# A change to a kernel

A Trainium2 kernel in raw Bass. Each change is traced through the code before it is run; then its result is given, and at the end why.

## The inputs

From the reference program:

~~~python
D_MODEL = 1024
BATCH = 1
SEQ = 512
DEPTH = 1
D_FF = 2816
ROPE_THETA = 10000.0
NORM_EPS = 1e-6
Q_BLOCK = 128
H_A = 8
Q_LORA = 384
KV_LORA = 256
D_NOPE = 64
D_ROPE_A = 32
D_V_A = 64
H_IDX = 8
D_IDX = 32
TOPK_MAX = 256
DIL_PAIRS = ((128, 1), (512, 4), (2048, 16))
N_GROUPS_B = 3
H_B = 4
D_HEAD_B = 64
N_MOD = 9
COLS = (Q_LORA, KV_LORA, D_ROPE_A, D_IDX, H_IDX, 3 * N_GROUPS_B * H_B * D_HEAD_B, 2 * D_MODEL)
D_IN = sum(COLS)
WIDTH_A = H_A * D_V_A
WIDTH_B = H_B * D_HEAD_B
D_MIX = D_MODEL
EPS = 1e-6
MLA_HEADS = 8
MLA_QK_NOPE = 64
MLA_QK_ROPE = 32
MLA_QK_DIM = MLA_QK_NOPE + MLA_QK_ROPE
MLA_V_DIM = 64
MLA_Q_RANK = 256
MLA_KV_RANK = 128
MLA_WIDTH = MLA_HEADS * MLA_V_DIM
ATTN_BLOCK = 128
RET_HEADS = 8
RET_HEAD_DIM = 64
RET_WIDTH = RET_HEADS * RET_HEAD_DIM
RET_CHUNK = 128
IN_SPLITS = (
    MLA_Q_RANK,
    MLA_KV_RANK,
    MLA_QK_ROPE,
    RET_WIDTH, RET_WIDTH, RET_WIDTH, RET_WIDTH,
)
IN_COLS = sum(IN_SPLITS)
PEER_HEADS = 8
PEER_N_KEYS = 128
def setup_inputs(seed=0):
    out = dict(first_inputs(seed))
    for name, value in second_inputs(seed + 1).items():
        if name != "x":
            out[name + "_2"] = value
    return out
def setup_inputs(seed=0):
    import zlib
    import numpy as np
    out = dict(_drawn_inputs(seed))
    spreads = {}
    factors = {'g_pre_ffn2': 2.712,
     'g_post_ffn2': 3.287,
     'g_q_norm_2': 8.0,
     'g_kv_norm_2': 5.061,
     'g_ret_norm_2': 18.271,
     'g_final_2': 7.821,
     'g_norm2_2': 5.245}
    for name, (base, spread) in spreads.items():
        noise = np.random.default_rng([zlib.crc32(name.encode()), seed]).standard_normal(out[name].shape)
        drawn = base * np.exp(spread * noise) if base else spread * noise
        out[name] = __import__('jax').numpy.asarray(drawn.astype(out[name].dtype))
    for name, factor in factors.items():
        out[name] = (out[name] * factor).astype(out[name].dtype)
    return out
~~~

## The kernel

This version passes the check below. Parts that the changes do not touch are left out, as marked.

~~~python
from contextlib import ExitStack
import numpy as np
import concourse.bass as bass
from concourse import mybir
F32 = mybir.dt.float32
F32R = mybir.dt.float32r
I32 = mybir.dt.int32
U32 = mybir.dt.uint32
ALU = mybir.AluOpType
ACT = mybir.ActivationFunctionType
AX = mybir.AxisListType
P = 128
S = 512
# ... lines 14 to 41 left out
PH, NKEY, KH, PK = 8, 128, 128, 16
# ... lines 43 to 97 left out
    def __init__(self, eng, sem, n=0):
        self.eng, self.sem, self.n = eng, sem, n
# ... lines 100 to 106 left out
class Bufs:
# ... lines 108 to 110 left out
    def sem(self, name):
        self.sems.append(self.nc.alloc_semaphore(name))
        return self.sems[-1]
    def split_pair(self, own, name, chunks):
        return [own.enter_context(self.nc.sbuf_tensor(f"{name}_{part}", [P, chunks, S], F32R)) for part in ("hi", "lo")]
    def load_early(self, sp, srcs, j=1):
# ... lines 117 to 133 left out
class WeightStream:
    def __init__(self, nc, b, own, tag, raw):
        self.nc, self.raw = nc, raw
        self.first = None
        self.before, self.dmas_before = 0, 0
# ... lines 139 to 141 left out
        self.hi = own.enter_context(nc.sbuf_tensor(f"{tag}_w_hi", [P, 2, SLOT], F32R))
        self.lo = own.enter_context(nc.sbuf_tensor(f"{tag}_w_lo", [P, 2, SLOT], F32R))
# ... lines 144 to 147 left out
    def load(self, sp, n, j, srcs, first=False):
# ... lines 149 to 164 left out
    def rest_early(self, dve):
        dve.wait_ge(self.hi_done, 1)
        self.nc.vector.tensor_tensor(self.lo[:, 0, :], self.early, self.hi[:, 0, :], ALU.subtract).then_inc(self.lo_done, 1)
    def rest(self, dve, n, j, width=SLOT):
        dve.wait_ge(self.hi_done, n + 1)
        self.nc.vector.tensor_tensor(self.lo[:, j, 0:width], self.raw[:, j, 0:width], self.hi[:, j, 0:width],
                                     ALU.subtract).then_inc(self.lo_done, 1)
# ... lines 172 to 176 left out
def add_chunk(nc, b, dve, w, acc, c_at, part, before, terms=DC, arrivals=()):
    for k in range(terms):
        c = b.silu_c[:, c_at + k:c_at + k + 1]
        for at, sem in arrivals:
# ... lines 181 to 196 left out
def stage_start(nc, b, d, h_hi, h_lo, ws, wg, wu):
# ... lines 198 to 200 left out
    with ExitStack() as own:
        def sb(name, shape, dt=F32):
            return own.enter_context(nc.sbuf_tensor(name, shape, dt))
# ... lines 204 to 260 left out
        with nc.Block() as block:
# ... lines 262 to 359 left out
            def _(dve):
# ... lines 361 to 404 left out
                nc.vector.tensor_tensor(ws.lo[:, 0, 0:DC * P], ws.raw[:, 0, 0:DC * P], ws.hi[:, 0, 0:DC * P],
                                        ALU.subtract).then_inc(gate_lo, 1)
# ... lines 407 to 411 left out
                def low(k):
                    dve.wait_ge(hi_done, k + 1)
                    nc.vector.tensor_tensor(h_lo[:, k, :], b.feat[:, k, :], h_hi[:, k, :], ALU.subtract).then_inc(lo_done, 1)
# ... lines 415 to 425 left out
                nc.vector.tensor_tensor(ws.lo[:, 0, DC * P:SLOT], ws.raw[:, 0, DC * P:SLOT], ws.hi[:, 0, DC * P:SLOT],
                                        ALU.subtract).then_inc(ws.lo_done, 1)
# ... lines 428 to 448 left out
    def load(self, sp, c, j, first=False):
# ... lines 450 to 548 left out
def stage_norm_close(nc, b, tag, scale_at, shift_at, h_hi, h_lo, post_row, ws, load_second, chunks, tiles=None):
# ... lines 550 to 557 left out
    with nc.Block() as block:
# ... lines 559 to 579 left out
        def _(dve):
            def low(k):
                dve.wait_ge(hi_done, k + 1)
                nc.vector.tensor_tensor(h_lo[:, k, :], b.feat[:, k, :], h_hi[:, k, :], ALU.subtract).then_inc(lo_done, 1)
# ... lines 584 to 624 left out
def stage_norm_queries(nc, b, tag, scale_at, shift_at, h, keep_tokens, src, raw, u_hi, u_lo, also):
# ... lines 626 to 640 left out
    with nc.Block() as block:
# ... lines 642 to 646 left out
        def _(pool):
            pool.wait_ge(second_hi, 1)
            pool.wait_ge(lo_done, DC)
            nc.gpsimd.tensor_tensor(u_lo[:, 1, :, :], raw, u_hi[:, 1, :, :], ALU.subtract)
        @block.scalar
        def _(act):
            act.wait_ge(b.early_in, early_count)
            nc.scalar.activation(u_hi[:, 0, :, :], early, ACT.Copy).then_inc(first_hi, 1)
# ... lines 655 to 665 left out
            nc.scalar.activation(u_hi[:, 1, :, :], raw, ACT.Copy).then_inc(second_hi, 1)
# ... lines 667 to 670 left out
        def _(dve):
            def low(k):
                dve.wait_ge(hi_done, k + 1)
                nc.vector.tensor_tensor(h_lo[:, k, :], b.feat[:, k, :], h_hi[:, k, :], ALU.subtract).then_inc(lo_done, 1)
# ... lines 675 to 679 left out
            nc.vector.tensor_tensor(u_lo[:, 0, :, :], early, u_hi[:, 0, :, :], ALU.subtract).then_inc(first_lo, 1)
# ... lines 681 to 691 left out
        def _(pe):
# ... lines 693 to 701 left out
            for k in range(DC):
# ... lines 703 to 706 left out
                split_products(nc, b.ps[:, 0, :], (u_hi[:, 0, k, :], u_lo[:, 0, k, :]), (h_hi[:, k, :], h_lo[:, k, :]), k == 0,
# ... lines 708 to 714 left out
def stage_split(nc, b, tag, src, y, ws, next_jobs):
# ... lines 716 to 718 left out
    LAST = DC // 2 - 1
    w = next_jobs[0][0].shape[-1]
    with nc.Block() as block:
# ... lines 722 to 734 left out
        def _(dve):
            for k in range(DC // 2):
                at = slice(k * w, (k + 1) * w)
                dve.wait_ge(*((ws.hi_done, 1) if k == LAST else (part_hi, k + 1)))
                nc.vector.tensor_tensor(ws.lo[:, 0, at], ws.early[:, at], ws.hi[:, 0, at],
                                        ALU.subtract).then_inc(ws.lo_done if k == LAST else part_lo, 1)
            for k in range(DC // 2):
                dve.wait_ge(hi_done, k + 1)
                nc.vector.tensor_tensor(y[1][:, k, :], src[:, k, :], y[0][:, k, :], ALU.subtract)
# ... lines 744 to 752 left out
def gate_up_slot(ws, sp, n, j, wg, wu, at, first=False):
    cols = bass.ds(at, P)
    ws.load(sp, n, j, [(0, DC, wg[:, :, cols]), (DC * P, DC, wu[:, :, cols])], first)
def stage_swiglu(nc, b, tag, wg, wu, w_down, h_hi, h_lo, ws, late, post_row, early):
# ... lines 757 to 762 left out
    with ExitStack() as own:
# ... lines 764 to 782 left out
        with nc.Block() as block:
# ... lines 784 to 861 left out
            def _(dve):
                for part in range(2):
                    base, c0, n = slots[part], firsts[part], counts[part]
                    def chunk(i, j, first=False, last=False, beside=True):
# ... lines 866 to 874 left out
                        nc.vector.tensor_tensor(gu_lo[:, i * 2 + j, :], gu[:, j, :], gu_hi[:, i * 2 + j, :],
                                                ALU.subtract).then_inc(gu_lo_done, 1)
# ... lines 877 to 1021 left out
def stage_project(nc, b, tag, jobs, weights, ropes=(), copies=(), beside=None, acts=(0, 2)):
    slots, w, w_in = 2, weights.w, weights.w_in
    with ExitStack() as own:
        tmp = own.enter_context(nc.sbuf_tensor(f"{tag}_tmp", [P, 4, 256], F32))
        multiplied = b.sem(f"{tag}_multiplied")
        def rope(dve, q):
# ... lines 1028 to 1040 left out
            nc.vector.tensor_tensor(x1, part(0), part(1), ALU.subtract)
# ... lines 1042 to 1125 left out
def stage_project_split(nc, b, tag, jobs, ws, add_row=None, ropes=(), norms=(), norms_after=0, multiplied_slots=0,
                        post_row=None, early=None):
    HALF = DC // 2
    with ExitStack() as own:
# ... lines 1130 to 1149 left out
        def rope(dve, q):
# ... lines 1151 to 1162 left out
            nc.vector.tensor_tensor(x1, tmp(0), tmp(1), ALU.subtract)
# ... lines 1164 to 1313 left out
    NB = 8
# ... lines 1315 to 1535 left out
def stage_gated_up(nc, b, d, parts, h, o_a, o_b, z, ws, next_jobs, first_in):
# ... lines 1537 to 1540 left out
    with ExitStack() as own:
# ... lines 1542 to 1557 left out
        with nc.Block() as block:
# ... lines 1559 to 1633 left out
            def _(dve):
                dve.wait_ge(first_hi, 1)
                nc.vector.tensor_tensor(ws.lo[:, 0, 0:DC * P], raw_first, ws.hi[:, 0, 0:DC * P],
                                        ALU.subtract).then_inc(first_lo, 1)
                for n, (src, hi, lo) in enumerate(chunks):
                    dve.wait_ge(split_hi, n + 1)
                    nc.vector.tensor_tensor(lo, src, hi, ALU.subtract).then_inc(split_lo, 1)
                    if n == DC - 1:
                        dve.wait_ge(ws.hi_done, 1)
                        nc.vector.tensor_tensor(ws.lo[:, 0, DC * P:2 * DC * P], raw_second[:, :], ws.hi[:, 0, DC * P:2 * DC * P],
                                                ALU.subtract).then_inc(ws.lo_done, 1)
                ws.rest(dve, 1, 1, (KA + KB) * P)
                for m in range(DC):
                    j = m % 2
                    if m + 1 < DC:
                        dve.wait_ge(half_hi, m + 1)
                        nc.vector.tensor_tensor(ws.lo[:, 0, 0:DC * P], ws.raw[:, 0, 0:DC * P], ws.hi[:, 0, 0:DC * P],
                                                ALU.subtract).then_inc(half_lo, 1)
                        dve.wait_ge(ws.hi_done, 2 * m + 3)
                        nc.vector.tensor_tensor(ws.lo[:, 0, DC * P:SLOT], ws.raw[:, 0, DC * P:SLOT], ws.hi[:, 0, DC * P:SLOT],
                                                ALU.subtract).then_inc(ws.lo_done, 1)
# ... lines 1655 to 1669 left out
                nc.vector.tensor_tensor(z[1][:, DC - 1, :], z_m, z[0][:, DC - 1, :], ALU.subtract).then_inc(z_done, 1)
                job_rest(ws, dve, next_jobs, 1)
            @block.gpsimd
            def _(pool):
                for m in range(DC - 1):
# ... lines 1675 to 1679 left out
                    nc.gpsimd.tensor_tensor(z[1][:, m, :], z_m, z[0][:, m, :], ALU.subtract).then_inc(z_done, 1)
# ... lines 1681 to 1819 left out
def stage_peer(nc, b, d, h, out, more_hots, u_hi, u_lo, sub_keys, sub_in):
    G = 2 * PH
# ... lines 1822 to 1825 left out
    NB = NKEY
    BATCH = 4
    PER_TILE = P // BATCH
# ... lines 1829 to 1839 left out
    FIRST = 10
    LAST = 6
    EVERY = (2, 2, 4)
    AHEAD = FIRST + sum(PER_TILE // e for e in EVERY) + LAST
# ... lines 1844 to 1847 left out
    ROUNDED = 2
# ... lines 1849 to 1860 left out
    feat = b.feat[:, :, :].rearrange("p a n -> p (a n)")
    u_raw = feat.rearrange("p (j o k c) -> p j o k c", j=2, o=2, k=DC)
# ... lines 1863 to 1868 left out
    def own_steps():
        units = [5 if AHEAD + c < NB else 2 for c in range(NB - 6)] + [0] * 6
# ... lines 1871 to 1885 left out
    with ExitStack() as own:
        def sb(name, shape, dt=F32):
            return own.enter_context(nc.sbuf_tensor(name, shape, dt))
        s = sb("peer_s", [P, TT, G, NKEY])
# ... lines 1890 to 1893 left out
        hots = [x.rearrange("p (o t k) -> p o t k", o=2, t=BATCH) for x in hots]
        w_hi, w_lo = (sb(f"expert_w_{part}", [P, 2, TD], F32R) for part in ("hi", "lo"))
        v_hi, v_lo = (sb(f"expert_v_{part}", [P, 2, D], F32R) for part in ("hi", "lo"))
        stage = [x[:, 0:NB * CHUNK].rearrange("p (k t) -> p k t", t=CHUNK)
                 for x in (rows4, b.x[:, :, :].rearrange("p a n -> p (a n)"))]
        top = sb("peer_top", [P, G, PK])
        top_i = sb("peer_top_i", [P, G, PK], U32)
        cand = sb("peer_cand", [P, HS, PK, PK])
        hot = cand
        best = sb("peer_best", [P, PH, PK])
        pos = sb("peer_pos", [P, PH, PK], U32)
        part_f = sb("peer_part_f", [P, 2, PH, PK])
        lists = sb("peer_lists", [P, 2, 3, NE])
        lists_t = sb("peer_lists_t", [P, ND, 3, P])
        sums = sb("peer_sums", [P, 2 * PH])
        near_gates = [sb("expert_near_gates", [P, NEAR_AT[1] * QUAD * CHUNK])[:, :], b.const("decay_mask"),
                      b.sin[:, :, :].rearrange("p a n -> p (a n)")]
        near_gates = [x.rearrange("p (c q t) -> p c q t", q=QUAD, t=CHUNK) for x in near_gates]
        expert = sb("expert", [P, NE], U32)
        dots = sb("peer_dots", [P, NE])
        act_w = sb("peer_act_w", [P, NE])
        keys = sb("peer_key_numbers", [P, NKEY])
        gate_banks = (0, 1, 2, 5)
        keys_ps = b.ps[:, 4, 3 * P:4 * P]
        spare = b.ps[:, 3, :]
        iota_ps = spare[:, 0:PK]
        top_ps = spare[:, PK:PK + 2 * HS * PK].rearrange("p (g k) -> p g k", k=PK)
        top_f = spare[:, 128:128 + 2 * HS * PK].rearrange("p (g k) -> p g k", k=PK)
        part_i = spare[:, 192:192 + 2 * HS * PK].bitcast(U32).rearrange("p (a h k) -> p a h k", a=2, k=PK)
        best_ps = spare[:, 256:256 + HS].unsqueeze(2)
        inverse_ps = spare[:, 260:260 + PH]
        sub_up = b.sem("peer_sub_keys_turned")
        sub_out = b.sem("peer_sub_keys_out")
        q_up = b.sem("peer_q_up")
        q_out = b.sem("peer_q_out")
        s_up = b.sem("peer_s_up")
        s_out = b.sem("peer_s_out")
        dots_kept = [b.sem(f"expert_dots_kept{k}") for k in range(NS)]
        dots_back = [b.sem(f"expert_dots_back{k}") for k in range(NS)]
        chain = b.sem("peer_route_chain")
        routed = b.sem("peer_routed")
        x_kept = b.sem("residual_kept")
        x_back = b.sem("residual_back")
        keys_in = b.sem("peer_key_numbers_in")
        keys_up = b.sem("peer_key_numbers_up")
        exp_done = b.sem("peer_exp_done")
        listed = b.sem("peer_listed")
        list_up = b.sem("peer_list_turned")
        list_out = b.sem("peer_list_out")
        first_hot = b.sem("peer_first_hot")
        second_hot = b.sem("peer_second_hot")
        gate_up = b.sem("peer_gate_up")
        gate_out = b.sem("peer_gate_out")
        gate_kept = [b.sem(f"peer_gate_kept{j}") for j in range(2)]
        gate_near = b.sem("peer_gate_near")
        gate_in = [b.sem(f"peer_gate_in{j}") for j in range(2)]
# ... lines 1950 to 1955 stand in the diff
        dot_up = b.sem("expert_dot_up")
        gelu_done = b.sem("expert_gelu_done")
        weighed = b.sem("expert_weighed")
        w_hi_done = b.sem("expert_w_hi_done")
        w_lo_done = b.sem("expert_w_lo_done")
        y_up = b.sem("expert_y_up")
        row_in = [b.sem(f"own_row_in{r}") for r in range(RING)]
        row_used = b.sem("own_row_used")
        own_gelu = b.sem("own_gelu")
        y_whole = [b.sem(f"expert_y_whole{i}") for i in range(ND)]
        final_chain = b.sem("final_chain")
        added = b.sem("final_added")
        squares = b.sem("final_squares")
        rooted = b.sem("final_rooted")
        ready = b.sem("final_ready")
        stored = b.sem("final_stored")
        dst = out.rearrange("a (i p) n -> p (a i) n", p=P)
# ... lines 1973 to 1985 stand in the diff
                    if c >= 4:
                        sp.wait_ge(v_lo_done, c - 2)
                    sp.dma_start(v_raw[j], v_blocks[(KEPT + c) % NB // 2]).then_inc(v_in[j], 16)
                def load_gates(q):
                    if q >= NEAR + 2:
                        sp.wait_ge(weighed, (q - 1) * QUAD)
                    sp.dma_start(gates_in[:, q % 2, :, :, :].rearrange("p c q t -> p c (q t)"),
                                 kept_gates[(KEPT // QUAD + q) % (NB // QUAD)]).then_inc(gate_in[q % 2], 16)
                def keep_dots(a):
                    sp.wait_ge(gelu_done, a + 1)
                    sp.dma_start(kept_dots[a], slots[a % NS]).then_inc(dots_kept[a % NS], 16)
                def load_dots(a):
                    v = NB + a
                    sp.wait_ge(w_lo_done, v - NS - KEPT + 1)
                    sp.dma_start(slots[v % NS], kept_dots[a]).then_inc(dots_back[v % NS], 16)
                load_q(1)
                at, n = CONSTS["keys"]
                sp.dma_start(keys[:, :], d["const_pack"][:, at:at + n]).then_inc(keys_in, 16)
                for p in range(2, PH):
                    load_q(p)
                load_u(0)
                sp.dma_start(kept_x, b.x[:, :, :]).then_inc(x_kept, 16)
                load_u(2)
                for a in range(0, AHEAD, 2):
                    for k in (a, a + 1):
                        if k < KEPT:
                            keep_dots(k)
                    if a == AHEAD - LAST:
                        sp.wait_ge(routed, whole_at[1])
                        load_v(0)
                        sp.wait_ge(gate_up, BATCHES)
                        load_v(2)
                    load_u(a + 4)
                for j in range(2):
                    sp.wait_ge(gate_kept[j], 16 * (CHUNKS // 2))
                sp.wait_ge(gate_near, CHUNKS)
                load_gates(NEAR)
                load_gates(NEAR + 1)
                for k in range(NS):
                    sp.wait_ge(dots_kept[k], 16 * (KEPT // NS))
                sp.dma_start(b.x[:, :, :], kept_x).then_inc(x_back, 16)
                for c in range(NB):
                    a = AHEAD + c + 4
                    if c % 2 == 0 and a < NB:
                        load_u(a)
                    if c % 2 and c + 3 < NB:
                        load_v(c + 3)
                    if c % QUAD == QUAD - 1 and NEAR + 2 <= c // QUAD + 2 < NB // QUAD:
                        load_gates(c // QUAD + 2)
                    if 0 <= c + NS - 1 - (NB - KEPT) < KEPT:
                        load_dots(c + NS - 1 - (NB - KEPT))
                sp.wait_ge(x_back, 16)
                for n, i in enumerate((OWN, 0, 1, 2)):
                    sp.wait_ge(ready, n + 1)
                    sp.dma_start(dst[:, i, :], b.tok[:, i, :]).then_inc(stored, 16)
                sp.wait_ge(stored, 16 * TT)
            @block.gpsimd
            def _(pool):
                def u_rest(n):
                    pool.wait_ge(u_hi_done, n + 1 - ROUNDED)
                    nc.gpsimd.tensor_tensor(u_lo[:, n % 2, :, :], u_raw[:, n // 2 % 2, n % 2, :, :], u_hi[:, n % 2, :, :],
                                            ALU.subtract).then_inc(u_lo_done, 1)
                def gather(k):
                    r = k % RING
                    if k >= RING:
                        pool.wait_ge(row_used, k - RING + 1)
                    nc.gpsimd.indirect_dma_start(
                        out=row_ring[r], out_offset=None, in_=u_rows if k < NE else v_rows,
                        in_offset=bass.IndirectOffsetOnAxis(ap=expert[:, k % NE:k % NE + 1], axis=0),
                    ).then_inc(row_in[r], 16)
                def weigh_marks(n):
                    i, t0 = n // PER_TILE, n % PER_TILE * BATCH
                    pool.wait_ge(second_hot, n + 1)
                    share = lists_t[:, i, 2, t0:t0 + BATCH].unsqueeze(2).to_broadcast([P, BATCH, NKEY])
                    nc.gpsimd.tensor_tensor(hots[n % HOTS][:, 0, :, :], hots[n % HOTS][:, 0, :, :], share,
                                            ALU.mult).then_inc(first_hot, 1)
                for n in range(ROUNDED, G + FIRST):
                    u_rest(n)
                done = FIRST
                for i in range(ND):
                    for n in range(i * PER_TILE, (i + 1) * PER_TILE):
                        weigh_marks(n)
                        if (n + 1) % EVERY[i] == 0:
                            u_rest(G + done)
                            done += 1
                for n in range(G + AHEAD - LAST, G + AHEAD):
                    u_rest(n)
                pool.wait_ge(routed, TT * SHARES)
                for k in range(4):
                    gather(k)
                pool.wait_ge(gate_up, BATCHES)
                for k in range(4, RING):
# ... lines 2078 to 2085 stand in the diff
            @block.vector
            def _(dve):
                link = Chain(dve, chain)
                def best_keys(i, q):
                    groups = range(2 * HS * q, 2 * HS * (q + 1))
                    for half in range(2):
                        at = slice(8 * half, 8 * half + 8)
                        for g in groups:
                            ins = nc.vector.max(top[:, g, at], s[:, i, g, :])
                        link(ins)
                        for g in groups:
                            ins = nc.vector.max_index(top_i[:, g, at], top[:, g, at], s[:, i, g, :])
                        if half:
                            link(ins)
                        else:
                            for g in groups:
                                ins = nc.vector.match_replace(s[:, i, g, :], top[:, g, at], s[:, i, g, :], -3e38)
                            link(ins)
                        yield
                    at = slice(groups[0], groups[-1] + 1)
                    nc.vector.tensor_copy(top_ps[:, :, :], top[:, at, :])
                    link(nc.vector.tensor_copy(top_f[:, :, :], top_i[:, at, :]))
                def best_pairs(i, q):
                    heads = range(HS * q, HS * (q + 1))
                    hs = slice(heads[0], heads[-1] + 1)
                    for h in heads:
                        a = top[:, 2 * h, :].unsqueeze(2).to_broadcast([P, PK, PK])
                        c = top_ps[:, 2 * (h % HS) + 1, :].unsqueeze(1).to_broadcast([P, PK, PK])
                        ins = nc.vector.tensor_tensor(cand[:, h % HS, :, :], a, c, ALU.add)
                    link(ins)
                    rows = {h: cand[:, h % HS, :, :].rearrange("p a c -> p (a c)") for h in heads}
                    for half in range(2):
                        at = slice(8 * half, 8 * half + 8)
                        for h in heads:
                            ins = nc.vector.max(best[:, h, at], rows[h])
                        link(ins)
                        for h in heads:
                            ins = nc.vector.max_index(pos[:, h, at], best[:, h, at], rows[h])
                        link(ins)
                        if half == 0:
                            for h in heads:
                                ins = nc.vector.match_replace(rows[h], best[:, h, at], rows[h], -3e38)
                            link(ins)
                    yield
                    nc.vector.tensor_scalar(part_i[:, 0, :, :], pos[:, hs, :], 4, None, ALU.logical_shift_right)
                    link(nc.vector.tensor_scalar(part_i[:, 1, :, :], pos[:, hs, :], PK - 1, None, ALU.bitwise_and))
                    nc.vector.tensor_copy(best_ps, best[:, hs, 0:1])
                    link(nc.vector.tensor_copy(part_f[:, :, hs, :], part_i[:, :, :, :]))
                    iota = iota_ps.unsqueeze(1).to_broadcast([P, HS * PK, PK])
                    hot3 = hot[:, :, :, :].rearrange("p h k c -> p (h k) c")
                    at = slice(q * HS * PK, (q + 1) * HS * PK)
                    if i >= 2:
                        dve.wait_ge(list_up, i - 1)
                    for g in range(2):
                        rank = part_f[:, g, hs, :].rearrange("p h k -> p (h k)").unsqueeze(2).to_broadcast([P, HS * PK, PK])
                        link(nc.vector.tensor_tensor(hot3, rank, iota, ALU.is_equal))
                        key = top_f[:, g:2 * HS:2, :].unsqueeze(2).to_broadcast([P, HS, PK, PK])
                        link(nc.vector.tensor_tensor(hot[:, :, :, :], hot[:, :, :, :], key, ALU.mult))
                        link(nc.vector.tensor_reduce(lists[:, i % 2, g, at], hot3, AX.X, ALU.add))
                    if i == OWN:
                        nc.vector.scalar_tensor_tensor(expert[:, at], lists[:, i % 2, 0, at], float(NKEY),
                                                       lists[:, i % 2, 1, at], ALU.mult, ALU.add)
                    w3 = lists[:, i % 2, 2, at].rearrange("p (h k) -> p h k", k=PK)
                    nc.vector.tensor_tensor(w3, best[:, hs, :], best_ps.to_broadcast([P, HS, PK]),
                                            ALU.subtract).then_inc(routed, 1)
                    dve.wait_ge(routed, ORDER.index((i, q)) + 1)
                    yield
                def route(shares):
                    for i, q in shares:
                        dve.wait_ge(s_out, 2 * HS * (q + 1))
                        yield from best_keys(i, q)
                        yield from best_pairs(i, q)
                def shares_of_head(i):
                    w3 = lists[:, i % 2, 2, :].rearrange("p (h k) -> p h k", k=PK)
                    dve.wait_ge(exp_done, i + 1)
                    link(nc.vector.tensor_reduce(sums[:, 0:PH], w3, AX.X, ALU.add))
                    link(nc.vector.reciprocal(inverse_ps, sums[:, 0:PH]))
                    nc.vector.tensor_tensor(w3, w3, inverse_ps.unsqueeze(2).to_broadcast([P, PH, PK]),
                                            ALU.mult).then_inc(listed, 1)
                def marks_of(n):
                    i, t0 = n // PER_TILE, n % PER_TILE * BATCH
                    if n % PER_TILE == 0:
                        dve.wait_ge(list_out, i + 1)
                    if n >= HOTS:
                        dve.wait_ge(gate_up, n - HOTS + 1)
                    every = keys_ps.unsqueeze(1).unsqueeze(1).to_broadcast([P, 2, BATCH, NKEY])
                    cols = lists_t[:, i, 0:2, t0:t0 + BATCH].unsqueeze(3).to_broadcast([P, 2, BATCH, NKEY])
                    nc.vector.tensor_tensor(hots[n % HOTS], cols, every, ALU.is_equal).then_inc(second_hot, 1)
                def weigh(m):
                    q = m // QUAD
                    if q < NEAR:
                        dve.wait_ge(gate_near, CHUNKS)
                    else:
                        dve.wait_ge(gate_in[q % 2], 16 * ((q - NEAR) // 2 + 1))
                    v = KEPT + m
                    if v < NB:
                        dve.wait_ge(gelu_done, v + 1)
                    else:
                        dve.wait_ge(dots_back[v % NS], 16 * ((v - NB) // NS + 1))
                    w = slots[v % NS].rearrange("p (c t) -> p c t", t=CHUNK)
                    if q < NEAR:
                        for k, near in enumerate(near_gates):
                            some = w[:, NEAR_AT[k]:NEAR_AT[k + 1], :]
                            ins = nc.vector.tensor_tensor(some, some, near[:, :, m, :], ALU.mult)
                        ins.then_inc(weighed, 1)
                    else:
                        nc.vector.tensor_tensor(w, w, gates_in[:, q % 2, :, m % QUAD, :], ALU.mult).then_inc(weighed, 1)
                def w_rest(m):
# ... lines 2194 to 2199 stand in the diff
                                            ALU.subtract).then_inc(v_lo_done, 1)
                def own_step(k):
                    r = k % RING
                    dve.wait_ge(row_in[r], 16 * (k // RING + 1))
                    if k >= NE:
                        dve.wait_ge(row_used, k)
                    if k < NE:
                        ins = nc.vector.tensor_tensor_reduce(row_ring[r], row_ring[r], h2, 1.0, 0.0, ALU.mult, ALU.add,
                                                             dots[:, k:k + 1])
                    elif k == NE:
                        ins = nc.vector.tensor_scalar(out_row, row_ring[r], act_w[:, 0:1], None, ALU.mult)
                    else:
                        ins = nc.vector.scalar_tensor_tensor(out_row, row_ring[r], act_w[:, k - NE:k - NE + 1], out_row,
                                                             ALU.mult, ALU.add)
                    ins.then_inc(row_used, 1)
                dve.wait_ge(keys_up, 1)
                for _step in route(ORDER[:BEFORE]):
                    pass
                dve.wait_ge(keys_up, 2)
                at, listed_tiles, marked = BEFORE, 0, 0
                for i in range(ND):
                    part_of = SHARES * BESIDE[i]
                    for k, _step in enumerate(route(ORDER[at:at + BESIDE[i]])):
                        if listed_tiles <= i + 1 and whole_at[listed_tiles] + (listed_tiles > 0) <= at + k // SHARES:
                            shares_of_head(listed_tiles)
                            listed_tiles += 1
                        if k or i:
                            while marked < i * PER_TILE + (k + 1) * PER_TILE // part_of:
                                marks_of(marked)
                                marked += 1
                    at += BESIDE[i]
                while listed_tiles < TT:
                    shares_of_head(listed_tiles)
                    listed_tiles += 1
                last = Chain(dve, final_chain)
                def store_ready(n, i):
                    dve.wait_ge(rooted, n + 1)
                    last(nc.vector.reciprocal(b.stat[:, i:i + 1], b.stat[:, i:i + 1]))
                    nc.vector.scalar_tensor_tensor(b.tok[:, i, :], b.x[:, i, :], b.stat[:, i:i + 1], b.rows[:, 5, :],
                                                   ALU.mult, ALU.mult).then_inc(ready, 1)
                weigh(0)
                v_rest(0)
# ... lines 2242 to 2247 stand in the diff
                        dve.wait_ge(own_gelu, 1)
                        dve.wait_ge(listed, TT)
                        link(nc.vector.tensor_tensor(act_w[:, :], act_w[:, :], lists[:, OWN % 2, 2, :], ALU.mult))
                    for n, k in enumerate(steps[m]):
                        own_step(k)
                        if n == 0 and m + 1 < NB:
                            w_rest(m + 1)
                    if not steps[m] and m + 1 < NB:
                        w_rest(m + 1)
                    if m == NB - 5:
                        dve.wait_ge(x_back, 16)
                        dve.wait_ge(row_used, 2 * NE)
                        last(nc.vector.tensor_tensor(out_row, out_row, b.rows[:, 4, :], ALU.mult))
                    if m == NB - 4:
                        nc.vector.tensor_tensor(b.x[:, OWN, :], b.x[:, OWN, :], out_row, ALU.add).then_inc(added, 1)
                    if m == NB - 2:
                        store_ready(0, OWN)
                for i in range(ND):
                    y = b.ps[:, 2 * i:2 * i + 2, :].rearrange("p a n -> p (a n)")
                    dve.wait_ge(y_whole[i], 1)
                    last(nc.vector.tensor_tensor(b.tok[:, i, :], y, b.rows[:, 4, :], ALU.mult))
                    nc.vector.tensor_tensor(b.x[:, i, :], b.x[:, i, :], b.tok[:, i, :], ALU.add).then_inc(added, 1)
                    if i:
                        store_ready(i, i - 1)
                store_ready(ND, ND - 1)
            @block.scalar
            def _(act):
                def u_round(n):
                    act.wait_ge(u_in[n // 2 % 2], 16 * (n // 4 + n // 2 % 2))
                    if n > 2:
                        act.wait_ge(q_up, min(n - 1, G) - 1)
                    if n - 2 >= G:
                        act.wait_ge(dot_up, n - 1 - G)
                    nc.scalar.activation(u_hi[:, n % 2, :, :].rearrange("p k c -> p (k c)"),
                                         u_raw[:, n // 2 % 2, n % 2, :, :].rearrange("p k c -> p (k c)"),
                                         ACT.Copy).then_inc(u_hi_done, 1)
                def v_round(m):
                    act.wait_ge(v_in[m // 2 % 2], 16 * (m // 4 + 1))
                    if m >= 2:
                        act.wait_ge(y_up, m - 1)
                    nc.scalar.activation(v_hi[:, m % 2, :], v_raw[m // 2 % 2][:, m % 2, :], ACT.Copy).then_inc(v_hi_done, 1)
                def w_round(m):
                    act.wait_ge(weighed, m + 1)
                    if m >= 2:
                        act.wait_ge(y_up, m - 1)
                    nc.scalar.activation(w_hi[:, m % 2, :], slots[(KEPT + m) % NS], ACT.Copy).then_inc(w_hi_done, 1)
                def gelu(a):
                    act.wait_ge(dot_up, a + 1)
                    if a >= NS + KEPT:
                        act.wait_ge(w_lo_done, a - NS - KEPT + 1)
                    elif a >= NS:
                        act.wait_ge(dots_kept[a % NS], 16 * (a // NS))
                    nc.scalar.activation(slots[a % NS], b.ps[:, 6 + a % 2, 0:TD], ACT.Gelu).then_inc(gelu_done, 1)
                def q_cols(g):
                    if g:
# ... lines 2303 to 2339 left out
                for g in range(G):
# ... lines 2341 to 2344 left out
                score_cols(G - 1)
                act.wait_ge(keys_in, 16)
                nc.scalar.activation(keys_ps, keys[:, :], ACT.Copy).then_inc(keys_up, 1)
                for a in range(FIRST):
# ... lines 2349 to 2353 left out
                    u_round(G + a + 2)
                done = FIRST
                for i in range(ND):
                    if i:
                        list_cols(i)
                    for n in range(i * PER_TILE, (i + 1) * PER_TILE):
                        gate_cols(n)
                        if (n + 1) % EVERY[i] == 0:
                            gelu(done)
                            u_round(G + done + 2)
# ... lines 2364 to 2367 left out
                for a in range(AHEAD - LAST, AHEAD):
                    if a == AHEAD - 2:
# ... lines 2370 to 2372 left out
                    u_round(G + a + 2)
                def square(n, i):
                    act.wait_ge(added, n + 1)
                    nc.scalar.activation(feat[:, i * D:(i + 1) * D], b.x[:, i, :], ACT.Square,
                                         accum_out=b.stat[:, i:i + 1]).then_inc(squares, 1)
                    act.wait_ge(squares, n + 1)
                    nc.scalar.activation(b.stat[:, i:i + 1], b.stat[:, i:i + 1], ACT.Sqrt, scale=1.0 / D,
                                         bias=b.const("eps")).then_inc(rooted, 1)
                for m in range(NB):
                    if m and AHEAD + m + 1 < NB:
                        u_round(G + AHEAD + m + 1)
                    if m + 1 < NB:
                        v_round(m + 1)
                        w_round(m + 1)
                    if AHEAD + m < NB:
                        gelu(AHEAD + m)
                    if m == NB - 3:
                        square(0, OWN)
                    if m == dots_end + 1:
                        act.wait_ge(row_used, NE)
                        nc.scalar.activation(act_w[:, :], dots[:, :], ACT.Gelu).then_inc(own_gelu, 1)
                for n in range(1, TT):
                    square(n, n - 1)
            @block.tensor
            def _(pe):
                ident = b.const("identity")
                def queries(g):
                    j, out = g % 2, b.ps[:, 6 + g % 2, :]
                    if g >= 3:
                        pe.wait_ge(q_out, g - 1)
                    if g >= ROUNDED:
                        pe.wait_ge(u_hi_done, g + 1 - ROUNDED)
                    for k in range(DC):
                        mm(nc, out, u_hi[:, j, k, :], h[0][:, k, :], k == 0, False)
                        mm(nc, out, u_hi[:, j, k, :], h[1][:, k, :], False, False)
                    if g >= ROUNDED:
                        pe.wait_ge(u_lo_done, g + 1 - ROUNDED)
                    for k in range(DC):
                        ins = mm(nc, out, u_lo[:, j, k, :], h[0][:, k, :], False, k == DC - 1)
                    ins.then_inc(q_up, 1)
                def key_scores(g):
                    pe.wait_ge(q_out, g + 1)
                    if g >= 2:
                        pe.wait_ge(s_out, g - 1)
                    for i in range(TT):
                        ins = mm(nc, b.ps[:, g % 2, i * P:(i + 1) * P], q_ring[:, g % 4, i * P:(i + 1) * P],
                                 sub_keys_t[:, g % 2, :], True, True)
                    ins.then_inc(s_up, 1)
                def dots_of(a):
                    j, out = a % 2, b.ps[:, 6 + a % 2, 0:TD]
                    if a < 2:
                        pe.wait_ge(q_out, G - 1 + a)
                    else:
                        pe.wait_ge(gelu_done, a - 1)
                    pe.wait_ge(u_hi_done, G + a + 1 - ROUNDED)
# ... lines 2428 to 2434 stand in the diff
                def sums_of(m):
                    j = m % 2
                    pe.wait_ge(v_lo_done, m + 1)
                    pe.wait_ge(w_lo_done, m + 1)
                    for i in range(ND):
                        tok = slice(i * P, (i + 1) * P)
                        for half in range(2):
                            at = slice(half * 512, half * 512 + 512)
                            ins = split_products(nc, b.ps[:, 2 * i + half, :], (w_hi[:, j, tok], w_lo[:, j, tok]),
                                                 (v_hi[:, j, at], v_lo[:, j, at]), m == 0, m == NB - 1)
                        if m == NB - 1:
                            ins.then_inc(y_whole[i], 1)
                    if m < NB - 1:
                        ins.then_inc(y_up, 1)
                def turn_lists(i):
                    pe.wait_ge(listed, i + 1)
                    for n in range(3):
                        ins = nc.tensor.transpose(b.ps[:, 4, n * P:(n + 1) * P], lists[:, i % 2, n, :], ident)
                    ins.then_inc(list_up, 1)
                def gates(n):
                    if n >= 4:
                        pe.wait_ge(gate_out, n - 3)
                    pe.wait_ge(first_hot, n + 1)
                    pe.wait_ge(second_hot, n + 1)
                    for t in range(BATCH):
                        ins = mm(nc, b.ps[:, gate_banks[n % 4], t * NKEY:(t + 1) * NKEY], hots[n % HOTS][:, 1, t, :],
                                 hots[n % HOTS][:, 0, t, :], True, True)
                    ins.then_inc(gate_up, 1)
                for g in range(G):
                    if g:
                        queries(g)
                    else:
                        pe.wait_ge(sub_in, 16)
                        for n in range(2):
                            ins = nc.tensor.transpose(b.ps[:, 5, n * P:(n + 1) * P], sub_keys[:, n, :], ident)
                        ins.then_inc(sub_up, 1)
                    if g == 1:
                        pe.wait_ge(sub_out, 1)
                    if g >= 1:
                        key_scores(g - 1)
                key_scores(G - 1)
                for a in range(FIRST):
                    if a == FIRST - 2:
                        turn_lists(0)
                    dots_of(a)
                done = FIRST
                for i in range(ND):
                    if i:
                        turn_lists(i)
                    for n in range(i * PER_TILE, (i + 1) * PER_TILE):
                        gates(n)
                        if (n + 1) % EVERY[i] == 0:
                            dots_of(done)
                            done += 1
                for a in range(AHEAD - LAST, AHEAD):
                    dots_of(a)
                pe.wait_ge(gate_out, BATCHES)
                for m in range(NB):
                    sums_of(m)
                    if AHEAD + m < NB:
                        dots_of(AHEAD + m)
# ... lines 2496 to 2515 left out
def stage_project_index(nc, b, jobs, ws, lat, ropes, lat_ropes, qi_ropes, norms, w_iq, homes, score, selection, v_moves):
# ... lines 2517 to 2528 left out
    with ExitStack() as own:
# ... lines 2530 to 2557 left out
        with nc.Block() as block:
# ... lines 2559 to 2683 left out
            def _(dve):
                roped = 0
                def rope(x1, x2, cos, sin):
# ... lines 2687 to 2698 left out
                    nc.vector.tensor_tensor(x1, part(0), part(1), ALU.subtract)
# ... lines 2700 to 2913 left out
        ws.before, ws.dmas_before, ws.first = 2 * DC, 32 * DC, True
# ... lines 2915 to 2934 left out
def mixer_two(nc, b, d):
    w_in = d["w_in_2"].rearrange("a k n -> (a k) n")
    with ExitStack() as mix:
# ... lines 2938 to 2967 left out
        with ExitStack() as mla:
# ... lines 2969 to 3010 left out
            with ExitStack() as att:
# ... lines 3012 to 3018 left out
                def split_retention(dve, p):
                    if p % 4 == 3 and p < HEADS * TT // 2:
                        k = DC // 2 + p // 4
                        Chain(dve, split_chain, p // 4)(nc.vector.tensor_copy(y[0][:, k, :], y_t[:, k, :]))
                        nc.vector.tensor_tensor(y[1][:, k, :], y_t[:, k, :], y[0][:, k, :], ALU.subtract)
# ... lines 3024 to 3032 left out
def peer(nc, b, d, out):
    with ExitStack() as own:
        h = b.split_pair(own, "query_h", DC)
        more_hots = own.enter_context(nc.sbuf_tensor("peer_hots", [P, 2, D], F32))
        u_hi, u_lo = (own.enter_context(nc.sbuf_tensor(f"expert_u_{part}", [P, 2, DC, P], F32R)) for part in ("hi", "lo"))
# ... lines 3038 to 3041 left out
        stage_norm_queries(nc, b, "nt5", 4, 12, h, b.tok[:, TT - 1, :], d["w_query_blocks"][0][:, 1, :, :],
                           more_hots[:, 1, :].rearrange("p (k c) -> p k c", k=DC), u_hi, u_lo, load_sub_keys)
        stage_peer(nc, b, d, h, out, more_hots, u_hi, u_lo, sub_keys, sub_in)
def build_program(nc, d, out, upto=99):
    b = Bufs(nc)
    b.n_freq = ROPE_A // 2 + DH // 2
    with ExitStack() as ctx:
        def sb(name, shape, dt=F32):
            return ctx.enter_context(nc.sbuf_tensor(name, shape, dt))
# ... lines 3051 to 3053 left out
        b.feat = sb("feat", [P, DC, S])
# ... lines 3055 to 3117 left out
~~~

## The check

Each version is built for the chip and then run in the instruction-level simulator with its race detector on. The run must end, and the outputs must be finite and agree with the reference within bounds. A version can fail by a data race, a semaphore race, a deadlock, NaN or inf, wrong values, a read of memory that it has not written, or a refusal by the build. The simulator fills memory that was never written with NaN and refuses most reads of bytes that still belong to an earlier tile.

## Change 1, to the kernel above

~~~diff
--- before.py
+++ after.py
@@ -1950,6 +1950,8 @@
         u_in = [b.sem(f"expert_u_in{j}") for j in range(2)]
         u_hi_done = b.sem("expert_u_hi_done")
         u_lo_done = b.sem("expert_u_lo_done")
+        u_lo_late = b.sem("expert_u_lo_done_by_vector")
+        BY_POOL = G + AHEAD + 1
         v_in = [b.sem(f"expert_v_in{j}") for j in range(2)]
         v_hi_done = b.sem("expert_v_hi_done")
         v_lo_done = b.sem("expert_v_lo_done")
@@ -1973,13 +1975,17 @@
         with nc.Block() as block:
             @block.sync
             def _(sp):
+                def raw_free(p):
+                    sp.wait_ge(u_lo_done, min(2 * p - 2, BY_POOL) - ROUNDED)
+                    if 2 * p - 2 > BY_POOL:
+                        sp.wait_ge(u_lo_late, 2 * p - 2 - BY_POOL)
                 def load_q(p):
                     if p >= 3:
-                        sp.wait_ge(u_lo_done, 2 * p - 2 - ROUNDED)
+                        raw_free(p)
                     sp.dma_start(u_raw[:, p % 2, :, :, :], q_blocks[p]).then_inc(u_in[p % 2], 16)
                 def load_u(a):
                     p = (G + a) // 2
-                    sp.wait_ge(u_lo_done, 2 * p - 2 - ROUNDED)
+                    raw_free(p)
                     sp.dma_start(u_raw[:, p % 2, :, :, :], u_blocks[a // 2]).then_inc(u_in[p % 2], 16)
                 def load_v(c):
                     j = c // 2 % 2
@@ -2078,8 +2084,6 @@
                     gather(k)
                 u_rest(G + AHEAD)
                 for c in range(NB):
-                    if AHEAD + c + 1 < NB:
-                        u_rest(G + AHEAD + c + 1)
                     for k in steps[c]:
                         if k + RING < 2 * NE:
                             gather(k + RING)
@@ -2194,6 +2198,10 @@
                     dve.wait_ge(w_hi_done, m + 1)
                     nc.vector.tensor_tensor(w_lo[:, m % 2, :], slots[(KEPT + m) % NS], w_hi[:, m % 2, :],
                                             ALU.subtract).then_inc(w_lo_done, 1)
+                def u_rest(n):
+                    dve.wait_ge(u_hi_done, n + 1 - ROUNDED)
+                    nc.vector.tensor_tensor(u_lo[:, n % 2, :, :], u_raw[:, n // 2 % 2, n % 2, :, :], u_hi[:, n % 2, :, :],
+                                            ALU.subtract).then_inc(u_lo_late, 1)
                 def v_rest(m):
                     dve.wait_ge(v_hi_done, m + 1)
                     nc.vector.tensor_tensor(v_lo[:, m % 2, :], v_raw[m // 2 % 2][:, m % 2, :], v_hi[:, m % 2, :],
@@ -2242,6 +2250,8 @@
                 w_rest(0)
                 for m in range(NB):
                     if m + 1 < NB:
+                        if BY_POOL + m < G + NB:
+                            u_rest(BY_POOL + m)
                         weigh(m + 1)
                         v_rest(m + 1)
                     if m == sums_at:
@@ -2428,7 +2438,10 @@
                     for k in range(DC):
                         mm(nc, out, u_hi[:, j, k, :], h[0][:, k, 0:TD], k == 0, False)
                         mm(nc, out, u_hi[:, j, k, :], h[1][:, k, 0:TD], False, False)
-                    pe.wait_ge(u_lo_done, G + a + 1 - ROUNDED)
+                    if G + a < BY_POOL:
+                        pe.wait_ge(u_lo_done, G + a + 1 - ROUNDED)
+                    else:
+                        pe.wait_ge(u_lo_late, G + a + 1 - BY_POOL)
                     for k in range(DC):
                         ins = mm(nc, out, u_lo[:, j, k, :], h[0][:, k, 0:TD], False, k == DC - 1)
                     ins.then_inc(dot_up, 1)
~~~

### Trace

1. Hunks in order.
   - (a) Adds the semaphore `u_lo_late` and the constant `BY_POOL = G + AHEAD + 1`.
   - (b) Sync: `raw_free(p)` replaces the single wait before `load_q` and `load_u` write `u_raw[:, p % 2]`.
   - (c) Pool: the loop over `c` loses `u_rest(G + AHEAD + c + 1)`; its gathers stay.
   - (d) Vector: a new `u_rest(n)` reads `u_raw` and `u_hi`, writes `u_lo[:, n % 2]` and increments `u_lo_late`.
   - (e) Vector loop: `u_rest(BY_POOL + m)` stands ahead of `weigh(m + 1)`.
   - (f) PE: `dots_of` picks `u_lo_done` or `u_lo_late` before its low products.

2. Constants. `PER_TILE` = 128/4 = 32 and G = 16. AHEAD = 10 + (16+16+8) + 6 = 56, so BY_POOL = 73. The names G, AHEAD and ROUNDED are all bound before the new line. NB = 128, so the last block index is n = 143.

3. Are all blocks split exactly once? Pool does n = 2..25, then G+done for done = 10..49 (26..65), then 66..71, then `u_rest(G + AHEAD)` = 72. That is 71 increments, and block n is increment n-1. Vector does 73+m while 73+m < 144, so m = 0..70 gives n = 73..143, 71 increments, and block n is increment n-72. The guard `m + 1 < NB` never cuts this short. Nothing is missing or doubled.

4. PE waits. a=56: G+a = 72 < 73, so it waits `u_lo_done` >= 71, which is block 72. a=57: `u_lo_late` >= 74-73 = 1, block 73. a=90: 107-73 = 34, and block 106 is increment 34. a=127: 144-73 = 71, the final increment. Each wait names its own block. Only Pool increments `u_lo_done` and only Vector increments `u_lo_late`, each on one in-order queue, so no foreign increment can meet a wait.

5. `raw_free`. Buffer p%2 last held blocks 2p-4 and 2p-3. p=37: 72 <= 73, so `u_lo_done` >= 70, which is block 71 = 2p-3. p=38: `u_lo_done` >= 71 (block 72) plus `u_lo_late` >= 1 (block 73). p=50: late >= 25, block 97 = 2p-3. p=71: late >= 67, block 139. For load_q(3), min(4,73)-2 = 2, as before. Does the wait also cover ACT's read of the raw data? `u_rest` itself waits `u_hi_done`, so the rounding has completed.

6. Vector's read of `u_raw` and `u_hi`: `dve.wait_ge(u_hi_done, n + 1 - ROUNDED)` is 72 for n=73. ACT rounds n=2 first as increment 1, so increment 72 is block 73. ACT reached it through `act.wait_ge(u_in[...])`, so the DMA landing is ordered transitively. No DMA can overwrite it before the `u_lo_late` increment.

7. Vector's write of `u_lo[:, n % 2]` is the riskiest access: PE may still be reading block n-2. `u_round(n)` waits `dot_up` >= n-1-G. For n=73 that is 56, so `dots_of(55)` (block 71) is complete. For n=74 it is 57, so `dots_of(56)` (block 72) is complete, and that product had waited for Pool's last `u_lo_done`. This orders the write after write between Pool and Vector as well. For n=143 it is 126, which is `dots_of(125)`, block 141. The line `act.wait_ge(dot_up, n - 1 - G)` closes it.

8. Can Vector hang on its new wait at trip m=0? `w_rest(0)` stands earlier and is unchanged. `u_round(73)` belongs to the ACT trip a=55 before the main loop, and needs `dots_of(55)`, which PE issues before `sums_of(0)` and which needs block 71 from Pool. Raw data for p=36 comes from `load_u(56)` at SP's a=52. None of these printed waits needs Vector's trip 0.

9. General trip m: `u_round(73+m)` opens ACT's trip m. Before it, ACT's trip m-1 needs `weighed` >= m+1 from Vector's `weigh(m)`, already done in trip m-1. `dot_up` >= 56+m needs PE's `dots_of(55+m)` after `sums_of(m-1)`, whose v and w rests ran in Vector's trip m-2. That product needs late >= m-1, block 71+m, also from trip m-2, and `gelu(53+m)` from ACT's trip m-3. Trip 1 uses the Pool block 72 instead. No edge returns to Vector's trip m.

10. ACT's `gelu(55+m)` may wait `w_lo_done` >= 56+m-NS-KEPT. NS and KEPT are not printed. Vector now stops with m+1 w rests done. Before the change the same gelu already stood before `w_round(m+1)` on ACT, hence before `w_rest(m+1)`, so it too had to proceed with only m+1 rests. The requirement is exactly the same and the earlier version completes.

11. Sync feed. At c=0, `load_u(60)` waits late >= 1, available from Vector's trip 0. At general even c, p = 38+c/2 and late >= 1+c, from trip c; the load carries blocks 76+c and 77+c, first wanted at trip c+3. At c=66, late >= 67 is trip 66, and blocks 142 and 143 are wanted at trips 69 and 70. Between them `load_v(c + 3)` waits `v_lo_done` >= c+1 (trip c-1), `load_gates` waits `weighed` >= c+1, and `load_dots` waits `w_lo_done` >= c. SP never needs a later trip than the one it serves.

12. Pool without the removed calls: the gathers keep `pool.wait_ge(row_used, k - RING + 1)`, so ring rows are still protected, and `own_step` waits `row_in`. Pool may run earlier, but no printed gather buffer depended on `u_hi_done`. The addresses behind `row_ring` are in omitted lines; later gathers only rewrite rows gated by `row_used`.

13. Alias with `feat`: `square(0, OWN)` at ACT's m=125 writes over `u_raw` bytes. It waits `added`, incremented by Vector after trip 70; moreover `gelu(127)` had waited `dot_up` = 128, and `dots_of(127)` had waited late = 71. All reads are finished.

14. Legality and values. The operands are [P, 8, 128] in SBUF, with full partitions from the same start quadrant, F32 minus F32R into F32R, the form of the other Vector rests. The arithmetic is fp32 on both engines. Between neighbours on Vector, `u_rest` shares no bytes with `weigh`, `w_rest` or `v_rest`, and no same-engine value passes through it. No SBUF is added. One semaphore more counts against the 256 on the core, of which some are reserved; the total and any release are in omitted lines.

15. Weighing: counts, buffer reuse and the wait graph all close. The riskiest new access is Vector's write of `u_lo` behind PE, closed by ACT's `dot_up` wait reached through `u_hi_done`. The remaining doubt is the semaphore total and hidden aliases. The forecast is a pass.

Verdict before the run: it passes the check (chance of passing: 93 in 100).

### Result

The version passed the check. It also gave the right result on a Trainium2 chip.

## Why change 1 passed

A near version failed with a data race:

~~~text
RaceCondition: Single-core race (core 0)
WRITE(feat) without proper synchronization with prior op READ(feat) which is Pool instruction #258, but this WRITE is only synchronized with Pool instructions through #251. The current op is SDMA packets on HWDGE queue of SP (qSPDynamicHW) engines 0,1,2,3,4,5,6,7,8,9,10,11,12,13,14,15 (#358 on engine 0).
Prior Instruction I-14215 :  PL TensorTensor wait:S[expert_u_hi_done]>=71 out=[dt.float32r@expert_u_lo_set:[[2048, 128], [1, 1024]]] in=[dt.float32@feat_set:[[4096, 128], [1, 1024]], dt.float32r@expert_u_hi_set:[[2048, 128], [1, 1024]]] op=AluOpType.subtract  update:S[expert_u_lo_done]++1
[cut]
~~~

From that version to this one:

~~~diff
--- before.py
+++ after.py
@@ -1977,7 +1977,6 @@
             def _(sp):
                 def raw_free(p):
-                    if 2 * p - 2 <= BY_POOL:
-                        sp.wait_ge(u_lo_done, 2 * p - 2 - ROUNDED)
-                    else:
+                    sp.wait_ge(u_lo_done, min(2 * p - 2, BY_POOL) - ROUNDED)
+                    if 2 * p - 2 > BY_POOL:
                         sp.wait_ge(u_lo_late, 2 * p - 2 - BY_POOL)
                 def load_q(p):
~~~

The easiest place to break is the hand-over at `load_u(60)`, p = 38, where the old contents of `u_raw` buffer 0 are blocks 72 and 73. Pool splits block 72 and Vector splits block 73, so the refill needs both engines. `sp.wait_ge(u_lo_done, min(2 * p - 2, BY_POOL) - ROUNDED)` gives min(74, 73) - 2 = 71, which is block 72. `u_lo_late` >= 74 - 73 = 1 is block 73.

The near version took only the `else` branch at p = 38 and waited for `u_lo_late` >= 1 alone. Its message names a Pool subtract with `wait:S[expert_u_hi_done]>=71`. By `n + 1 - ROUNDED` that is n = 72, which reads `feat`, and an SP DMA writes `feat`. The message numbers the DMA only as #358 on engine 0 and does not name the call; by the code it is likely `load_u(60)`.

Vector's block 73 does not imply block 72. Its chain goes back through `u_hi_done` >= 72 and `dot_up` >= 56 to `dots_of(55)`, which waited only for `u_lo_done` >= 70, block 71.

The code sets the counts and the message shows the missing order. The rule is that a refill must be ordered after every engine that reads the old bytes. The Trainium skill's big-picture page says that engines run in parallel and synchronize only through semaphores. The near version on a chip: not run.

The trace in hindsight. The forecast was right. Step 5 decided it: at p = 38 it found `u_lo_done` >= 71 for block 72 plus `u_lo_late` >= 1 for block 73, exactly the pair of which the near version kept only the second. Steps 6 and 7 close the read of `u_hi` and the overwrite of `u_lo`, and steps 8 to 11 close the wait graph.



Step 12 left the addresses behind `row_ring` to omitted lines, and step 14 left the semaphore total there. The pass settles the total for this build and shows no race from aliasing in the simulated run. The chip run gave the right result.

To carry over. When the later part of a job moves to another engine with its own semaphore, check the first buffer refill whose old contents were read by both engines: unless the new engine's count implies the old engine's last block, or other waits or a barrier already order the refill after both, it needs the old engine's final count as well as the new engine's count for the last block that it read there (here its first).
